# A change to a kernel

A Trainium2 kernel in raw Bass. Each change is traced through the code before it is run; then its result is given, and at the end why.

## The inputs

From the reference program:

~~~python
D_MODEL = 1024
BATCH = 1
SEQ = 512
DEPTH = 1
HEAD_DIM = 64
ROPE_THETA = 10000.0
RMS_EPS = 1e-6
NEG_INF = -1e30
Q_BLOCK = 64
A_HEADS = 8
IDX_HEADS = 8
IDX_DIM = 32
DSA_TOPK_MAX = 256
B_HEADS = 8
B_KV_HEADS = 2
B_GROUP = B_HEADS // B_KV_HEADS
CMP_LEN = 32
CMP_STRIDE = 16
CMP_HIDDEN = 128
SLC_LEN = 64
SLC_TOPN = 16
WINDOW = 512
N_GROUPS = 4
EXPERTS_PER_GROUP = 8
N_EXPERTS = N_GROUPS * EXPERTS_PER_GROUP
TOP_K_INNER = 2
D_EXPERT = 256
MOE_BLOCK = 256
IN_SPLITS = (A_HEADS * HEAD_DIM, HEAD_DIM, HEAD_DIM, IDX_HEADS * IDX_DIM, IDX_DIM, IDX_HEADS,
             B_HEADS * HEAD_DIM, 6 * B_KV_HEADS * HEAD_DIM, 3 * B_HEADS, D_MODEL, D_MODEL)
IN_WIDTH = sum(IN_SPLITS)
SPLIT_POINTS = tuple(int(v) for v in np.cumsum(IN_SPLITS)[:-1])
DEPTH_2 = 2
MIX_WIDTH = D_MODEL
ATT_WIDTH = MIX_WIDTH // 2
FOURIER_WIDTH = MIX_WIDTH - ATT_WIDTH
N_HEADS = 8
HEAD_DIM_2 = ATT_WIDTH // (2 * N_HEADS)
V_HEAD_DIM = 2 * HEAD_DIM_2
N_FGROUPS = 4
Q_BLOCK_2 = 128
def setup_inputs(seed=0):
    out = dict(first_inputs(seed))
    for name, value in second_inputs(seed + 1).items():
        if name != "x":
            out[name + "_2"] = value
    return out
def setup_inputs(seed=0):
    import zlib
    import numpy as np
    out = dict(_drawn_inputs(seed))
    spreads = {}
    factors = {'pe_k': 8.0,
     'b_group': 8.0,
     'b_expert': 8.0,
     'norm_final': 2.699,
     'ln_in_g_2': 5.126,
     'ln_in_b_2': 3.022,
     'subln_g_2': 38.45,
     'b_f_2': 34.529,
     'ln1_g_2': 3.953,
     'ln1_b_2': 3.587,
     'ln2_g_2': 3.871,
     'ln2_b_2': 10.131}
    for name, (base, spread) in spreads.items():
        noise = np.random.default_rng([zlib.crc32(name.encode()), seed]).standard_normal(out[name].shape)
        drawn = base * np.exp(spread * noise) if base else spread * noise
        out[name] = jnp.asarray(drawn.astype(out[name].dtype))
    for name, factor in factors.items():
        out[name] = (out[name] * factor).astype(out[name].dtype)
    return out
~~~

## The kernel

This version passes the check below. Parts that the changes do not touch are left out, as marked.

~~~python
from contextlib import ExitStack
import math
import numpy as np
import concourse.bass as bass
from concourse import mybir
F32 = mybir.dt.float32
F32R = mybir.dt.float32r
I32 = mybir.dt.int32
U32 = mybir.dt.uint32
ALU = mybir.AluOpType
ACT = mybir.ActivationFunctionType
AX = mybir.AxisListType.X
P = 128
S = 512
D = 1024
NT = S // P
# ... lines 17 to 19 left out
NEXP = 32
# ... lines 21 to 26 left out
ALPHA = (2.0 * 2) ** 0.25
RAW = 4
HL = 3
class Queue:
# ... lines 31 to 38 left out
    def wait(self, *toks):
        for t in toks:
            if t is None:
                continue
            if isinstance(t, list):
                self.wait(*t)
            elif self.seen.get(t[0], 0) < t[1]:
                self.seen[t[0]] = t[1]
                self.put(lambda e, t=t: e.wait_ge(t[0], t[1]))
    def do(self, fn, *toks):
        self.wait(*toks)
        self.n += 1
        self.loose = False
        sem = self.sem
        self.put(lambda e: fn(e).then_inc(sem, 1))
        return (sem, self.n)
    def go(self, fn, *toks):
        self.wait(*toks)
        self.loose = True
        self.put(fn)
    def last(self):
        assert not self.loose
        return (self.sem, self.n) if self.n else None
# ... lines 62 to 64 left out
def dma(q, slot, out, in_, *toks):
    q.wait(*toks)
    slot.n += 16
    q.eng.dma_start(out, in_).then_inc(slot.key, 16)
    return (slot.key, slot.n)
# ... lines 70 to 74 left out
        self.pos, self.top = 0, 0
# ... lines 76 to 88 left out
    def f(self, *dims):
        return self.place(F32, *dims)
    def r(self, *dims):
        return self.place(F32R, *dims)
def build_program(nc, io):
    ctx = ExitStack()
    with ctx:
        semnames = []
        def newsem(name):
            semnames.append(name)
            return ctx.enter_context(nc.semaphore("s_" + name))
        V, A, T = Queue(nc.vector, "V"), Queue(nc.scalar, "A"), Queue(nc.tensor, "T")
        G, Y = Queue(nc.gpsimd, "G"), Queue(nc.sync, "Y")
        slots = {}
        def slot(name):
            if name not in slots:
                slots[name] = Slot(newsem("d_" + name))
            return slots[name]
        M = Memory(nc)
        ti = M.place(I32, 96)
        bank = [ctx.enter_context(nc.psum_tensor(f"b{i}", [P, 512], F32)) for i in range(8)]
        pf = [None] * 8
        H2 = nc.dram_tensor("s_h2", [S, D], F32).ap()
        GT = nc.dram_tensor("s_gt", [16, P, S], F32).ap()
        TB = nc.dram_tensor("s_tb", [P * TCOLS, 4], I32).ap()
        Y2 = nc.dram_tensor("s_y2", [2 * S, D], F32).ap()
        def phase(name):
            ends = [q.last() for q in (V, A, T, G)]
            for q in (V, A, T, G):
                q.wait(*[t for t in ends if t and t[0] != q.sem], q.last())
                q.sem, q.n = newsem(f"{q.name}_{name}"), 0
            return ends
        def fr(ap):
            return ap.bitcast(F32)
        phase("init")
        ident = M.f(P)
        zeros = M.f(256)
        mneg = M.f(4)
        eps = M.f(4)
# ... lines 128 to 140 left out
        t_ident = G.do(lambda e: e.affine_select(out=ident, in_=ident, compare_op=ALU.not_equal, fill=1.0, base=0,
                                                 pattern=[[-1, P]], channel_multiplier=1), z0)
# ... lines 143 to 147 left out
        t_eps = G.do(lambda e: e.memset(eps[:, 0:1], -0.5), t_mneg)
        chunks = []
# ... lines 150 to 193 left out
        W = Stream()
# ... lines 195 to 221 left out
        def mm3(b, pairs, start, stop, *toks):
            (xh, xl), (yh, yl) = pairs
            T.wait(*toks)
            T.go(lambda e: e.matmul(b, xh, yh, start=start, stop=False, skip_group_check=True))
            T.go(lambda e: e.matmul(b, xh, yl, start=False, stop=False, skip_group_check=True))
            return T.do(lambda e: e.matmul(b, xl, yh, start=False, stop=stop, skip_group_check=True))
        def gemm_tok(xhi, xlo, kt, ks, width, nblocks, banks, evac, xready, hook=None):
            for j in range(nblocks):
                bs = banks[j % len(banks)]
                for s in range(kt // ks):
                    hi, lo, ready = W.use()
                    for kk in range(ks):
                        k = s * ks + kk
                        for t in range(NT):
                            sl = slice(t * P, t * P + P)
# ... lines 237 to 243 left out
        def gemm_feat(xhi, xlo, kt, banks, fdone, xready, hook=None):
            for s in range(kt // 4):
                hi, lo, ready = W.use()
                for kk in range(4):
                    k = s * 4 + kk
                    for f in range(2):
                        sl = slice(f * P, f * P + P)
                        tk = mm3(bank[banks[f]][:, :], ((hi[:, kk, sl], lo[:, kk, sl]), (xhi[:, k, :], xlo[:, k, :])),
                                 k == 0, k == kt - 1, ready, xready, pf[banks[f]] if k == 0 else None)
                        fdone[f] = tk
# ... lines 254 to 276 stand in the diff
        invf = M.f(32)
        posf = M.f(4)
# ... lines 279 to 282 left out
        PTC = [M.f(512) for _ in range(2)]
        BD = M.f(2, 2, 128)
        AT0 = M.pos
        TM = M.f(4, 1024)
        TM1 = M.pos
        HThi, HTlo = M.r(8, 512), M.r(8, 512)
        HT1 = M.pos
        X = M.f(4, 1024)
        XN = [PJ[:, 0, 0:1024], PJ[:, 1, 0:1024]]
# ... lines 292 to 308 stand in the diff
            dst = PJ[:, t, 448 * j:448 * j + 448]
            if t % 2:
                return V.do(lambda e: e.tensor_copy(dst, b[:, 0:448]), tk)
            return A.do(lambda e: e.activation(dst, b[:, 0:448], ACT.Copy), tk)
        QA, KA, VA, QI, KI, WI, QB, KVB, GB = 0, 512, 576, 640, 896, 928, 936, 1448, 2216
        RTr = [RT[:, i, :].rearrange("p (t d) -> p t d", t=4) for i in range(12)]
        WK = [M.f(3, 512)]
        tp = dma(A, slot("pos"), ti[:, 0:4], io["c_pos"])
# ... lines 317 to 325 left out
        for which, dst, off, add in (("sin", 2, 0.0, 0.0), ("cos", 3, 0.25, math.pi / 2)):
# ... lines 327 to 343 left out
        def rope(E, src, dst, nh, half, cs, sn, tm, *toks):
# ... lines 345 to 351 left out
            for i, (x, y) in enumerate(((x1, c), (x2, s), (x1, s), (x2, c))):
                tk = E.do(lambda e, i=i, x=x, y=y: e.tensor_tensor(tmp[i], x, y, ALU.mult), *toks)
# ... lines 354 to 361 left out
        RL = [TM[:, 2, 0:512], TM[:, 3, 0:512], TM[:, 2, 512:1024], TM[:, 3, 512:1024]]
        rlf = [t_qi] * 4
        AC = WK[0]
        def stack_steps(res, src, n, nrow, b, tmp, tmpfree, out, outfree, mcol, *toks):
            di, d, td = doubled(src, n, nrow // n, *toks)
            yield
            T.wait(pf[b], t_ident, td)
# ... lines 369 to 383 left out
        _, tk_ki = stack(PJ[:, :, KI:KI + 32], 32, 96, 0, hI[0], None, kI, None, 2, t_ki, tproj)
# ... lines 385 to 411 left out
        WA = {qt: AC[:, qt - 1, 0:(qt + 1) * P] for qt in (1, 2, 3)}
        WB = {qt: TM[:, qt - 1, 0:(qt + 1) * P] for qt in (1, 2, 3)}
# ... lines 414 to 428 left out
        GS = [M.f(512) for _ in range(4)]
        gsf = [None] * 4
        W.limit = 20 + 16
        n = 0
        for fp in range(8):
            bs = [(0, 1), (2, 3), (4, 5), (6, 7)][fp % 4]
            fd = [None, None]
            gemm_feat(HThi, HTlo, 8, bs, fd, None, hook=lambda: next(steps, None))
            for f in range(2):
                i = n % 4
                ta = A.do(lambda e, i=i, b=bs[f]: e.activation(GS[i], bank[b][:, :], ACT.Sigmoid), fd[f], gsf[i])
# ... lines 440 to 442 left out
        for _ in steps:
            pass
        phase("cmp")
        for q in (A, V, G):
            q.wait(*gsf)
        M.pos = TM1
# ... lines 449 to 452 left out
        Zt = M.f(16, 64)
        hid = M.f(2, 64)
# ... lines 455 to 457 left out
        wl = [dma(A, slot("w1k"), w1v["k"].rearrange("p a (b c) -> p (a b) c", c=P), io["w1_k"].rearrange("(j p) c -> p j c", p=P)),
              dma(A, slot("w1v"), w1v["v"].rearrange("p a (b c) -> p (a b) c", c=P), io["w1_v"].rearrange("(j p) c -> p j c", p=P)),
              dma(A, slot("w2"), w2[:, 0, :], io["w2_k"]), dma(A, slot("w2"), w2[:, 1, :], io["w2_k"]), dma(A, slot("w2"), w2[:, 2, :], io["w2_v"]),
              dma(A, slot("pe"), peT[:, 0, :], io["pe_k"]), dma(A, slot("pe"), peT[:, 1, :], io["pe_v"])]
        wl = [wl[0], wl[1], wl[4], wl[6]]
        tsg = A.do(lambda e: e.activation(GNS, PJ[:, :, GB:GB + 24], ACT.Sigmoid))
        for hi_, lo_ in VE:
            for x in (hi_, lo_):
                for c in (0, 128):
# ... lines 467 to 472 stand in the diff
                b = kvh
                di, d, td = doubled(PJ[:, :, col + 64 * kvh:col + 64 * kvh + 64], 64, 2)
                T.wait(pf[b], td)
                for t in range(NT):
                    tt = T.do(lambda e, t=t, d=d, b=b: e.transpose(bank[b][:, t * P:t * P + P], d[:, t, :], ident))
                dupf[di] = tt
                x = KV2[kvh]
                V.do(lambda e, x=x, b=b: e.tensor_copy(x[0:64, :], bank[b][0:64, :]), tt, kvf[kvh])
                tv = V.do(lambda e, x=x, b=b: e.tensor_copy(x[64:128, 0:511], bank[b][64:128, 1:512]), tt)
                pf[b] = tv
                z = Zt[:, :, 32 * kvh:32 * kvh + 31]
                pe_b = lambda k: peT[:, s_, k:k + 8].unsqueeze(2).broadcast_to([P, 8, 31])
                s0 = x[:, 0:496].rearrange("p (n j two) -> p j two n", j=8, two=2)[:, :, 0, :]
                s1 = x[:, 16:512].rearrange("p (n j two) -> p j two n", j=8, two=2)[:, :, 0, :]
                V.do(lambda e, z=z, s0=s0, pb=pe_b(0): e.tensor_tensor(z[:, 0:8, :], s0, pb, ALU.add), tv, wl, zf)
                tzv = V.do(lambda e, z=z, s1=s1, pb=pe_b(8): e.tensor_tensor(z[:, 8:16, :], s1, pb, ALU.add), tv)
                kvf[kvh] = tzv
            b = 2
# ... lines 491 to 503 stand in the diff
                    w2d = w2[:, 0:2, :].rearrange("p a b -> p (a b)")
                    tt = T.do(lambda e, kvh=kvh, w2d=w2d: e.matmul(bank[5][:, 32 * kvh:32 * kvh + 31], w2d, hid[:, 0, 32 * kvh:32 * kvh + 31], start=True, stop=True,
                                                                   skip_group_check=True), ta)
                tk0 = V.do(lambda e: e.memset(kcT, 0.0))
                for kvh in range(2):
                    for r in (0, 64):
                        tkc = V.do(lambda e, kvh=kvh: e.tensor_copy(kcT[r:r + 64, kvh, r // 2:r // 2 + 31], bank[5][r:r + 64, 32 * kvh:32 * kvh + 31]), tt, tk0)
                pf[5] = tkc
            else:
                T.wait(pf[6], ta)
                for kvh in range(2):
                    tt = T.do(lambda e, kvh=kvh: e.matmul(bank[6][0:31, 64 * kvh:64 * kvh + 64], hid[:, 1, 32 * kvh:32 * kvh + 31], w2[:, 2, :], start=True, stop=True,
                                                          skip_group_check=True))
# ... lines 517 to 532 left out
        SC = TM[:, 2, :].rearrange("p (t h n) -> p t h n", t=4, h=8)
# ... lines 534 to 537 left out
        for pr in range(4):
            b = pr % 2
            T.wait(pf[b])
# ... lines 541 to 563 left out
        for kvh in range(2):
            b = kvh
            T.wait(pf[b], v)
# ... lines 567 to 577 left out
        M.pos = AT0
        PTb = [(M.r(4, 512), M.r(4, 512))]
        assert M.pos <= TM1
        M.pos = VE1
# ... lines 582 to 588 left out
        M.pos = OAB
        OA = (M.r(4, 512), M.r(4, 512))
        OB = (M.r(4, 512), M.r(4, 512))
        M.pos = ring0
# ... lines 593 to 607 left out
        def prep_kv(i):
# ... lines 609 to 613 left out
            T.wait(pf[b], td)
# ... lines 615 to 651 left out
        def pv_part(bi, kt):
            B_ = branches[bi]
# ... lines 654 to 657 left out
            T.wait(tH[4 * bi + 3])
            started = kt > 0
            if kt == 0 and (B_["first"] or B_["cmp"]):
                T.wait(pf[ob])
# ... lines 662 to 683 left out
        for i in range(NS + 10):
            k = i - 1
            if 0 <= k < NS:
                bi, qt = todo[k]
                B_ = branches[bi]
# ... lines 689 to 730 left out
            if i < NS:
                bi, qt = todo[i]
                B_ = branches[bi]
# ... lines 734 to 743 left out
                T.wait(pf[sb_], tq, kvtok[B_["kv"]])
# ... lines 745 to 749 left out
            if 0 <= k < NS:
# ... lines 751 to 753 left out
                T.wait(pf[tb_], tP[k])
                for kt in range(qt + 1):
                    ef[k % 4] = tT[k] = T.do(lambda e, kt=kt: e.transpose(bank[tb_][:, kt * P:kt * P + P], E[:, kt * P:kt * P + P], ident))
            if pv_here:
                pv_part((i - 9) // 4, (i - 9) % 4)
        phase("merge")
        M.pos = FX
        X1 = M.f(4, 1024)
        X1E = M.pos
        MThi, MTlo = M.r(8, 512), M.r(8, 512)
# ... lines 764 to 770 stand in the diff
            g = GL[i % 2]
            s_ = slot(f"gl{i % 2}")
            dma(A, s_, g[:, 0:2, :], GT[2 * i:2 * i + 2].rearrange("f p n -> p f n"), glf[i % 2])
            glt[i] = dma(A, s_, g[:, 2:4, :], GT[8 + 2 * i:10 + 2 * i].rearrange("f p n -> p f n"))
        load_gates(0)
        load_gates(1)
        for i in range(4):
# ... lines 778 to 781 left out
            for f in range(2):
                ta = V.do(lambda e, f=f, o=o, i=i: e.tensor_tensor(MM[f][:, 0, :], bank[o + f][:, :], GL[i % 2][:, f, :], ALU.mult), fa[f], glt[i])
# ... lines 784 to 788 left out
                th = V.do(lambda e, f=f, k=k: e.tensor_copy(MThi[:, k, :], MM[f][:, 0, :]), tc)
                tl = V.do(lambda e, f=f, k=k: e.tensor_tensor(MTlo[:, k, :], MM[f][:, 0, :], fr(MThi[:, k, :]), ALU.subtract), th)
# ... lines 791 to 793 left out
        tx = [dma(A, slot("x"), X1, io["x"].rearrange("(t p) n -> p t n", p=P))]
# ... lines 795 to 798 left out
        M.pos = X1E
        HThi, HTlo = M.r(8, 512), M.r(8, 512)
        XN = [M.f(1024) for _ in range(2)]
        gB = M.f(1024)
        st = M.f(16)
        scr = M.f(1024)
        wr = M.f(8, 36)
        wrh, wrl = M.r(8, 36), M.r(8, 36)
        br = M.f(36)
        tg = dma(A, slot("g"), gB, io["norm_ffn"].partition_broadcast(P))
        twr = [dma(A, slot("wr"), wr[:, :, 0:4], io["w_group"].rearrange("(k p) n -> p k n", p=P)),
# ... lines 810 to 834 stand in the diff
        UT = M.f(128)
        ON = M.f(128)
# ... lines 837 to 885 left out
        T.wait(pf[6], pf[7], v, gu, go_)
# ... lines 887 to 946 left out
        G.wait(t_fill, v)
# ... lines 948 to 969 left out
        for j in range(NOVER):
            v = V.do(lambda e, j=j: e.scalar_tensor_tensor(out=OI[:, j, 0:8], in0=OE[:, j:j + 1].to_broadcast([P, 8]), scalar=1024.0, in1=IOF[:, 0:8], op0=ALU.mult, op1=ALU.add), v)
            v = V.do(lambda e, j=j: e.scalar_tensor_tensor(out=OI[:, j, 8:10], in0=OE[:, j:j + 1].to_broadcast([P, 2]), scalar=256.0, in1=IOF[:, 8:10], op0=ALU.mult, op1=ALU.add), v)
        OIi = M.f(8, 10).bitcast(I32)
        t_oi = V.do(lambda e: e.tensor_copy(OIi[:, 0:NOVER, :], OI[:, 0:NOVER, :]), v)
        XG = [M.f(1024) for _ in range(2)]
        XT = [(M.r(8, 128), M.r(8, 128)) for _ in range(2)]
        SG = [M.f(256) for _ in range(2)]
        AT = [(M.r(2, 128), M.r(2, 128)) for _ in range(2)]
        YS = [M.f(1024) for _ in range(2)]
# ... lines 980 to 986 stand in the diff
            s_ = slot(f"xg{i}")
            G.wait(xgf[i], t_tab, t_h2)
            s_.n += 16
            G.put(lambda e: e.indirect_dma_start(XG[i], None, H2, bass.IndirectOffsetOnAxis(TAB[:, c, 0:1].bitcast(U32), 0),
                                                 bounds_check=S - 1, oob_is_err=False).then_inc(s_.key, 16))
            gtok[c] = (s_.key, s_.n)
        tyall = []
        def tokens_in(c):
            i = c % 2
            hi, lo = XT[i]
            for g in range(2):
                b = 4 + g
                T.wait(pf[b], gtok[c])
                for k in range(4):
                    tt = T.do(lambda e, k=k, g=g, b=b: e.transpose(bank[b][:, k * P:k * P + P], XG[i][:, (4 * g + k) * P:(4 * g + k + 1) * P], ident))
                pv = bank[b][:, :].rearrange("p (k n) -> p k n", k=4)
                h, l = hi[:, 4 * g:4 * g + 4, :], lo[:, 4 * g:4 * g + 4, :]
                th = A.do(lambda e, h=h, pv=pv: e.activation(h, pv, ACT.Copy), tt, xtf[i])
                tl = V.do(lambda e, h=h, l=l, pv=pv: e.tensor_tensor(l, pv, fr(h), ALU.subtract), th)
# ... lines 1006 to 1008 left out
        def expert(c, getw, xready):
            i = c % 2
            hi, lo = XT[i]
            b = i
            for s_ in range(4):
                wh, wl_, ready, done = getw()
# ... lines 1015 to 1019 left out
            ta = A.do(lambda e: e.activation(SG[i], bank[i][:, 0:256], ACT.Silu), tk, sgf[i])
# ... lines 1021 to 1024 left out
            T.wait(pf[b], tv)
# ... lines 1026 to 1047 left out
            G.wait(ty1)
            s_.n += 16
            G.put(lambda e: e.indirect_dma_start(Y2, bass.IndirectOffsetOnAxis(TAB[:, c, 1:2].bitcast(U32), 0), YS[i], None,
                                                 bounds_check=2 * S - 1, oob_is_err=False).then_inc(s_.key, 16))
# ... lines 1052 to 1073 left out
        for q in (V, A, G):
            q.wait(*ysf)
        wg_rows = io["w_gate_up"].rearrange("e k n -> (e k) n")
        wd_rows = io["w_down"].rearrange("e k n -> (e k) n")
        OW = [M.f(2, 512) for _ in range(2)]
        OWR = [(M.r(2, 512), M.r(2, 512)) for _ in range(2)]
        owf = [[None, None], [None, None]]
        now = [0]
        def over_w(j):
            s = [0]
            def get():
# ... lines 1085 to 1087 left out
                G.wait(owf[i][0], t_oi)
# ... lines 1089 to 1102 left out
                hi, lo = OWR[i]
                th = A.do(lambda e: e.activation(hi, OW[i], ACT.Copy), (sl_.key, sl_.n), owf[i][1])
                tl = V.do(lambda e: e.tensor_tensor(lo, OW[i], fr(hi), ALU.subtract), th)
                owf[i][0] = tl
                vw = lambda x: x.rearrange("p a b -> p (a b)").rearrange("p (a b) -> p a b", a=a_)
                def done(tk):
                    owf[i][1] = tk
                return vw(hi), vw(lo), [th, tl], done
            return get
# ... lines 1112 to 1117 stand in the diff
        gather(NEXP)
        gather(NEXP + 1)
        for j in range(NOVER):
            c = NEXP + j
# ... lines 1122 to 1127 left out
        for q in engines:
            q.wait(*[t for t in ends if t], *ysf)
        for q in engines:
            kept, q.kept = q.kept, None
            with q.eng.If(many[q.name] > 0):
                for fn in kept:
                    fn(q.eng)
            q.seen = seen[q.name]
# ... lines 1136 to 1187 stand in the diff
        sel8 = M.f(4, 128)
        TOE = M.f(896)
        lamb = M.f(8)
        LPm = M.f(4, 32)
# ... lines 1192 to 1197 stand in the diff
            for hh in range(2):
                tbo = G.do(lambda e, pr=pr, hh=hh: e.memset(bdo[64 * hh:64 * hh + 64, pr, 2 * pr + hh:2 * pr + hh + 1], 1.0 / 64), G.last())
        tse = G.do(lambda e: e.memset(sel8[0:8, :, :], 1.0), tbo)
        sv = sel8[0:8, :, :].rearrange("p r (h d) -> p r h d", h=2)
        tse = G.do(lambda e: e.affine_select(out=sv, in_=sv, compare_op=ALU.is_equal, fill=0.0, base=0,
                                             pattern=[[-2, 4], [-1, 2], [0, 64]], channel_multiplier=1), tse)
        tio = G.do(lambda e: e.iota(TOE.bitcast(I32), pattern=[[-1, 896]], base=384, channel_multiplier=1))
# ... lines 1205 to 1210 stand in the diff
            HThi, HTlo = M.r(8, 512), M.r(8, 512)
            CT0 = M.pos
            CThi, CTlo = M.r(8, 512), M.r(8, 512)
            CT1 = M.pos
            tlp = dma(A, slot("lp"), LPm, io["lam_params_2"][l].partition_broadcast(P))
            tsg_ = dma(A, slot("sg"), subg[:, 0:1], io["subln_g_2"][l])
            tbf = dma(A, slot("bf"), bfc[:, 0:4], io["b_f_2"][l])
            v = V.do(lambda e: e.tensor_tensor(LPm[:, 0:4:2, :], LPm[:, 0:4:2, :], LPm[:, 1:4:2, :], ALU.mult), tlp)
            v = V.do(lambda e: e.tensor_reduce(lamb[:, 0:2], LPm[:, 0:4:2, :], AX, ALU.add), v)
            a = A.do(lambda e: e.activation(lamb[:, 2:4], lamb[:, 0:2], ACT.Exp), v)
# ... lines 1221 to 1228 stand in the diff
            wfR = (M.r(4, 128), M.r(4, 128))
            c1 = M.f(256)
            wf = M.f(4, 128)
            tc1 = dma(A, slot("c1"), c1, io["c_c128"])
            twf = dma(A, slot("wf"), wf, io["w_f_2"][l].rearrange("g c d -> c g d"))
            v = V.do(lambda e: e.tensor_copy(C1s[0], c1), tc1)
# ... lines 1235 to 1241 stand in the diff
                return V.do(lambda e: e.tensor_tensor(lo, b, fr(hi), ALU.subtract), th)
            for fp in range(2):
                fd = [None, None]
                bs = (4, 5) if fp == 0 else (6, 7)
                gemm_feat(HThi, HTlo, 8, bs, fd, tht)
# ... lines 1247 to 1250 left out
            for g in range(4):
                for t2 in range(2):
                    b = n % 4
                    n += 1
                    for tt_ in range(2):
                        t = 2 * t2 + tt_
                        sl = slice(t * P, t * P + P)
# ... lines 1258 to 1260 left out
            for cs_ in range(2):
                for s_ in range(2):
                    hi, lo, ready = W.use()
# ... lines 1264 to 1272 left out
            for g in range(4):
                tk = mm3(bank[g][:, :], ((wfR[0][:, g, :], wfR[1][:, g, :]), (uT[0][:, g, :], uT[1][:, g, :])), True, True, tu[g], twf, pf[g])
                bias = bfc[:, g:g + 1]
# ... lines 1276 to 1300 left out
            OO = M.f(4, 512)
            sm2 = M.f(4, 16)
            SQ = [QK[:, t, 0:512] for t in range(NT)]
# ... lines 1304 to 1327 left out
            def pv_part(h, kt):
# ... lines 1329 to 1331 left out
                T.wait(tH[4 * h + 3])
                if hh == 0 and kt == 0:
                    T.wait(pf[OBK])
# ... lines 1335 to 1342 left out
            for i in range(-6, NS + 9):
# ... lines 1344 to 1394 left out
                if 0 <= k < NS:
                    T.wait(pf[TBK[k % 2]], tE[k])
                    for kt in range(4):
                        ef[k % 4] = tT[k] = T.do(lambda e: e.transpose(bank[TBK[k % 2]][:, kt * P:kt * P + P], Eb[k % 4][:, 0, kt * P:kt * P + P], ident))
                part(i + 5)
                part(i + 5)
                if (i + 3) % 4 == 0 and (i + 3) // 4 < 8:
                    h = (i + 3) // 4
# ... lines 1403 to 1414 stand in the diff
                    k = k0 + kk
                    for t in range(NT):
                        sl = slice(t * P, t * P + P)
                        b = 4 + t - 4 * j
                        tk = mm3(bank[b][:, :], ((CThi[:, k, sl], CTlo[:, k, sl]), (hi[:, kk, :], lo[:, kk, :])), first and kk == 0, last and kk == 1,
                                 ready, ready_rows.get(k), pf[b] if first and kk == 0 else None)
                        if last and kk == 1:
# ... lines 1422 to 1425 left out
            for pr in range(4):
                ta = A.do(lambda e: e.activation(SQ[pr], OO[:, pr, :], ACT.Square), too)
# ... lines 1428 to 1439 left out
            for pr in range(4):
# ... lines 1441 to 1443 left out
                a = A.do(lambda e: e.activation(CThi[:, pr, :], OO[:, pr, :], ACT.Copy), v)
                rows[pr] = V.do(lambda e: e.tensor_tensor(CTlo[:, pr, :], OO[:, pr, :], fr(CThi[:, pr, :]), ALU.subtract), a)
            wo_chunk(0, 0, False, False, rows)
            wo_chunk(0, 2, False, True, rows)
            tg1 = [dma(A, slot("lg"), gB, io["ln1_g_2"][l:l + 1, :].rearrange("a n -> (a n)").partition_broadcast(P)),
# ... lines 1449 to 1455 stand in the diff
            FAh, FAl = M.r(22, 512), M.r(22, 512)
            gB, bB = M.f(1024), M.f(1024)
            SL = [M.f(512) for _ in range(2)]
# ... lines 1459 to 1467 stand in the diff
                fa, fb = [None, None], [None, None]
                gemm_feat(HThi, HTlo, 8, (o, o + 1), fa, tht)
                s2 = []
                for f in range(2):
                    k = f
                    ta = A.do(lambda e, k=k, b=o + f: e.activation(SL[k], bank[b][:, :], ACT.Silu), fa[f], slf[k])
                    pf[o + f] = ta
                    s2.append((k, ta))
                gemm_feat(HThi, HTlo, 8, (o + 2, o + 3), fb, tht)
                for f in range(2):
                    k, ta = s2[f]
                    u = UP[f]
                    tv = V.do(lambda e, k=k, b=o + 2 + f, u=u: e.tensor_tensor(u, bank[b][:, :], SL[k], ALU.mult), fb[f], ta, upf[f])
                    pf[o + 2 + f] = tv
                    slf[k] = tv
                    th = A.do(lambda e, u=u, i=i, f=f: e.activation(FAh[:, 2 * i + f, :], u, ACT.Copy), tv)
# ... lines 1484 to 1494 stand in the diff
        "w_in_2", "lam_params_2", "subln_g_2", "w_f_2", "b_f_2", "w_o_2", "ln1_g_2", "ln1_b_2", "w_gu_2", "w_down_2", "ln2_g_2",
        "ln2_b_2", "c_cos", "c_sin", "c_c128"]
def constants():
    inv = (10000.0 ** (-np.arange(32, dtype=np.float64) / 32)).astype(np.float32)
    s = np.arange(S)
    w = 2 * np.pi * ((s[:, None] * s[None, :]) % S) / S
# ... lines 1501 to 1521 left out
def kernel(**inputs):
# ... lines 1523 to 1526 left out
    io = {n: nc.dram_tensor("in_" + n, a.shape, mybir.dt.from_np(a.dtype), kind="ExternalInput").ap() for n, a in arrays.items()}
    io["out"] = nc.dram_tensor("out_y", (S, D), F32, kind="ExternalOutput").ap()
# ... lines 1529 to 1531 left out
~~~

## The check

Each version is built for the chip and then run in the instruction-level simulator with its race detector on. The run must end, and the outputs must be finite and agree with the reference within bounds. A version can fail by a data race, a semaphore race, a deadlock, NaN or inf, wrong values, a read of memory that it has not written, or a refusal by the build. The simulator fills memory that was never written with NaN and refuses most reads of bytes that still belong to an earlier tile.

## Change 1, to the kernel above

~~~diff
--- before.py
+++ after.py
@@ -254,23 +254,61 @@
                 W.used_by(tk)
                 if hook:
                     hook()
-        def turn(src, t, hi, lo, bs, *toks):
-            for g in range(2):
-                b = bs[g]
-                T.wait(pf[b], t_ident, *toks)
-                for k in range(4):
-                    tt = T.do(lambda e, k=k, g=g, b=b: e.transpose(bank[b][:, k * P:k * P + P], src[:, (4 * g + k) * P:(4 * g + k + 1) * P], ident))
-                pv = bank[b][:, :].rearrange("p (k n) -> p k n", k=4)
-                h, l = hi[:, 4 * g:4 * g + 4, t * P:t * P + P], lo[:, 4 * g:4 * g + 4, t * P:t * P + P]
-                th = A.do(lambda e, h=h, pv=pv: e.activation(h, pv, ACT.Copy), tt)
-                tl = V.do(lambda e, h=h, l=l, pv=pv: e.tensor_tensor(l, pv, fr(h), ALU.subtract), th)
-                pf[b] = tl
-            return tt, tl
-        def rms_rows(x, st, scr, toks):
-            for t in range(NT):
-                ta = A.do(lambda e, t=t: e.activation(scr, x[:, t, :], ACT.Square, accum_out=st[:, 8 + t:9 + t]), toks, A.last())
-            tv = V.do(lambda e: e.tensor_scalar(st[:, 4:8], st[:, 8:12], 1.0 / D, 1e-6, ALU.mult, ALU.add), ta)
-            return G.do(lambda e: e.tensor_tensor(st[:, 0:4], st[:, 4:8], eps[:, 0:1].to_broadcast([P, 4]), ALU.pow), tv, t_eps)
+        def skew(n, *stages):
+            for i in range(n + len(stages) - 1):
+                for k, f in enumerate(stages):
+                    if 0 <= i - k < n:
+                        f(i - k)
+        def turning(src, hi, lo, ready, done, banks=(0, 1, 2, 3)):
+            def flip(t):
+                for g in range(2):
+                    b = banks[2 * (t % 2) + g]
+                    T.wait(pf[b], t_ident, ready[t])
+                    for k in range(4):
+                        tt = T.do(lambda e: e.transpose(bank[b][:, k * P:k * P + P], src(t)[:, (4 * g + k) * P:(4 * g + k + 1) * P], ident))
+                    done[t] = (tt, None)
+            def halve(t):
+                for g in range(2):
+                    b = banks[2 * (t % 2) + g]
+                    pv = bank[b][:, :].rearrange("p (k n) -> p k n", k=4)
+                    h, l = hi[:, 4 * g:4 * g + 4, t * P:t * P + P], lo[:, 4 * g:4 * g + 4, t * P:t * P + P]
+                    th = A.do(lambda e: e.activation(h, pv, ACT.Copy), done[t][0])
+                    pf[b] = tl = V.do(lambda e: e.tensor_tensor(l, pv, fr(h), ALU.subtract), th)
+                done[t] = (done[t][0], tl)
+            return flip, halve
+        def rms_stages(x, st, scr, ready, rs):
+            sqd = [None] * NT
+            def square(t):
+                sqd[t] = A.do(lambda e: e.activation(scr, x[:, t, :], ACT.Square, accum_out=st[:, 8 + t:9 + t]), ready[t], A.last())
+            def root(t):
+                tv = V.do(lambda e: e.tensor_scalar(st[:, 4 + t:5 + t], st[:, 8 + t:9 + t], 1.0 / D, 1e-6, ALU.mult, ALU.add), sqd[t])
+                rs[t] = G.do(lambda e: e.tensor_tensor(st[:, t:t + 1], st[:, 4 + t:5 + t], eps[:, 0:1], ALU.pow), tv, t_eps)
+            return square, root
+        def ln_stages(x, gb, bb, ln, ready, gtoks, out, half0=False):
+            bn = ln[:, 0:48].rearrange("p (t s w) -> p t s w", t=4, s=2)
+            mv = ln[:, 48:56].rearrange("p (t w) -> p t w", t=4)
+            rs, nm = ln[:, 56:60], ln[:, 60:64]
+            tk = {}
+            def stats(t):
+                v = None
+                for s_ in ((1,) if half0 else (0, 1)):
+                    v = V.do(lambda e: e.bn_stats(bn[:, t, s_, :], x[:, t, 512 * s_:512 * s_ + 512]), ready[t])
+                v = V.do(lambda e: e.bn_aggr(mv[:, t, :], bn[:, t, :, :].rearrange("p s w -> p (s w)")), v)
+                v = V.do(lambda e: e.tensor_scalar(nm[:, t:t + 1], mv[:, t, 1:2], 1e-5, None, ALU.add), v)
+                tk[t] = G.do(lambda e: e.tensor_tensor(rs[:, t:t + 1], nm[:, t:t + 1], eps[:, 0:1], ALU.pow), v, t_eps)
+            def apply(t):
+                v = V.do(lambda e: e.tensor_scalar(nm[:, t:t + 1], mv[:, t, 0:1], rs[:, t:t + 1], -1.0, ALU.mult, ALU.mult), tk[t])
+                tk[t] = A.do(lambda e: e.activation(x[:, t, :], x[:, t, :], ACT.Identity, bias=nm[:, t:t + 1], scale=rs[:, t:t + 1]), v)
+            def gain(t):
+                tk[t] = V.do(lambda e: e.tensor_tensor(x[:, t, :], x[:, t, :], gb, ALU.mult), tk[t], gtoks)
+            def offset(t):
+                g = G.do(lambda e: e.tensor_tensor(x[:, t, 0:384], x[:, t, 0:384], bb[:, 0:384], ALU.add), tk[t], gtoks)
+                v = V.do(lambda e: e.tensor_tensor(x[:, t, 384:1024], x[:, t, 384:1024], bb[:, 384:1024], ALU.add), tk[t])
+                out[t] = [g, v]
+            return stats, apply, gain, offset
+        def ln_half0(x, ln, t, tok):
+            bn = ln[:, 0:48].rearrange("p (t s w) -> p t s w", t=4, s=2)
+            return V.do(lambda e: e.bn_stats(bn[:, t, 0, :], x[:, t, 0:512]), tok)
         FX = M.pos
         PJ = M.f(4, 2240)
         RT = M.f(12, 128)
@@ -292,17 +330,17 @@
         gB = PJ[:, 2, 0:1024]
         st = M.f(16)
         scr = PJ[:, 3, 0:1024]
-        tx = dma(A, slot("x"), X, io["x"].rearrange("(t p) n -> p t n", p=P))
+        xv = io["x"].rearrange("(t p) n -> p t n", p=P)
+        tx = [dma((A, Y)[t % 2], slot(f"x{t}"), X[:, t, :], xv[:, t, :]) for t in range(NT)]
         tg = dma(A, slot("g"), gB, io["norm_mix"].partition_broadcast(P))
         W.limit = 20
         for _ in range(RAW):
             W.load()
-        tr_ = rms_rows(X, st, scr, [tx])
-        xf = [None, None]
-        for t in range(NT):
-            tn = V.do(lambda e, t=t: e.scalar_tensor_tensor(out=XN[t % 2], in0=X[:, t, :], scalar=st[:, t:t + 1], in1=gB,
-                                                            op0=ALU.mult, op1=ALU.mult), tr_, tg, xf[t % 2])
-            xf[t % 2], tht = turn(XN[t % 2], t, HThi, HTlo, (2 * (t % 2), 2 * (t % 2) + 1), tn)
+        rs_, nrm, done = [None] * NT, [None] * NT, [None] * NT
+        def scale1(t):
+            nrm[t] = V.do(lambda e: e.scalar_tensor_tensor(out=XN[t % 2], in0=X[:, t, :], scalar=st[:, t:t + 1], in1=gB,
+                                                           op0=ALU.mult, op1=ALU.mult), rs_[t], tg, done[t - 2][0] if t > 1 else None)
+        skew(NT, *rms_stages(X, st, scr, tx, rs_), scale1, *turning(lambda t: XN[t % 2], HThi, HTlo, nrm, done))
         phase("proj")
         M.pos = HT1
         def ev_proj(j, t, b, tk):
@@ -467,6 +505,7 @@
                     tz = V.do(lambda e, x=x, c=c: e.tensor_copy(x[:, :, c:c + 64], zeros.rearrange("p (a b) -> p a b", a=4)), t_zero)
         kvf = [None, None]
         zf = None
+        tz31 = V.do(lambda e: e.memset(Zt[:, :, 31:32], 0.0))
         tbd = None
         for s_, (nm, col) in enumerate((("k", KVB), ("v", KVB + 128))):
             for kvh in range(2):
@@ -491,13 +530,9 @@
             T.wait(pf[b], tzv, wl)
             for j in range(16):
                 wj = w1v[nm].rearrange("p a (b c) -> p (a b) c", c=P)[:, j, :]
-                for kvh in range(2):
-                    th = T.do(lambda e, j=j, wj=wj, kvh=kvh: e.matmul(bank[3 + kvh][:, 0:31], wj, Zt[:, j, 32 * kvh:32 * kvh + 31], start=j == 0, stop=j == 15,
-                                                                      skip_group_check=True), pf[3 + kvh] if j == 0 else None)
+                th = T.do(lambda e: e.matmul(bank[3][:, 0:63], wj, Zt[:, j, 0:63], start=j == 0, stop=j == 15), pf[3] if j == 0 else None, tz31)
             zf = th
-            for kvh in range(2):
-                ta = A.do(lambda e, s_=s_, kvh=kvh: e.activation(hid[:, s_, 32 * kvh:32 * kvh + 31], bank[3 + kvh][:, 0:31], ACT.Silu), th)
-                pf[3 + kvh] = ta
+            pf[3] = ta = A.do(lambda e: e.activation(hid[:, s_, 0:63], bank[3][:, 0:63], ACT.Silu), th)
             if nm == "k":
                 T.wait(pf[5])
                 for kvh in range(2):
@@ -764,7 +799,7 @@
         GL = [M.f(4, 512) for _ in range(2)]
         MM = [M.f(2, 512) for _ in range(2)]
         assert M.pos <= OAB
-        W.limit = 36 + 8 + 8
+        W.limit = len(chunks)
         glf = [None, None]
         glt = {}
         def load_gates(i):
@@ -810,25 +845,26 @@
                dma(A, slot("wr"), wr[:, :, 4:36], io["w_expert"].rearrange("(k p) n -> p k n", p=P))]
         tbr = [dma(A, slot("br"), br[:, 0:4], io["b_group"].partition_broadcast(P)),
                dma(A, slot("br"), br[:, 4:36], io["b_expert"].partition_broadcast(P))]
-        tr_ = rms_rows(X1, st, scr, [])
-        xf = [None, None]
-        for t in range(NT):
-            tn = V.do(lambda e, t=t: e.scalar_tensor_tensor(out=XN[t % 2], in0=X1[:, t, :], scalar=st[:, t:t + 1], in1=gB,
-                                                            op0=ALU.mult, op1=ALU.mult), tr_, tg, xf[t % 2])
-            t1, tht = turn(XN[t % 2], t, HThi, HTlo, (2 * (t % 2), 2 * (t % 2) + 1), tn)
-            t2 = dma(G, slot(f"h2{t % 2}"), H2[t * P:t * P + P, :], XN[t % 2], tn)
-            xf[t % 2] = [t1, t2]
-        t_h2 = [xf[0][1], xf[1][1]]
+        rs_, nrm, done, th2 = [None] * NT, [None] * NT, [None] * NT, [None] * NT
+        def scale2(t):
+            nrm[t] = V.do(lambda e: e.scalar_tensor_tensor(out=XN[t % 2], in0=X1[:, t, :], scalar=st[:, t:t + 1], in1=gB,
+                                                           op0=ALU.mult, op1=ALU.mult), rs_[t], tg, [done[t - 2][0], th2[t - 2]] if t > 1 else None)
+            th2[t] = dma(Y, slot(f"h2{t % 2}"), H2[t * P:t * P + P, :], XN[t % 2], nrm[t])
+        skew(NT, *rms_stages(X1, st, scr, [None] * NT, rs_), scale2, *turning(lambda t: XN[t % 2], HThi, HTlo, nrm, done))
+        t_h2 = [th2[2], th2[3]]
+        tht = [done[t][1] for t in range(NT)]
         t1 = V.do(lambda e: e.tensor_copy(wrh, wr), twr[1])
         t1 = V.do(lambda e: e.tensor_tensor(wrl, wr, fr(wrh), ALU.subtract), t1)
         LG = M.f(4, 36)
+        LT_ = M.f(512)
+        for k in range(8):
+            tk = mm3(bank[4][0:36, :], ((wrh[:, k, :], wrl[:, k, :]), (HThi[:, k, :], HTlo[:, k, :])), k == 0, k == 7, tht, t1, pf[4] if k == 0 else None)
+        pf[4] = ta = A.do(lambda e: e.activation(LT_[0:36, :], bank[4][0:36, :], ACT.Copy), tk)
+        T.wait(ta, pf[5])
         for t in range(NT):
-            b = 4 + t % 2
-            sl = slice(t * P, t * P + P)
-            for k in range(8):
-                tk = mm3(bank[b][:, 0:36], ((HThi[:, k, sl], HTlo[:, k, sl]), (wrh[:, k, :], wrl[:, k, :])), k == 0, k == 7, tht, t1, pf[b] if k == 0 else None)
-            pf[b] = V.do(lambda e, t=t, b=b: e.tensor_tensor(LG[:, t, :], bank[b][:, 0:36], br, ALU.add), tk, tbr[1])
-        tlg = pf[b]
+            tt = T.do(lambda e: e.transpose(bank[5][:, 64 * t:64 * t + 36], LT_[0:36, t * P:t * P + P], ident[0:36, 0:36]))
+        tlg = pf[5] = V.do(lambda e: e.tensor_tensor(LG, bank[5][:, 0:256].rearrange("p (t n) -> p t n", t=4)[:, :, 0:36],
+                                                     br.unsqueeze(1).broadcast_to([P, 4, 36]), ALU.add), tt, tbr[1])
         RS = M.f(16, 128)
         s4 = M.f(24, 4)
         IO32 = M.f(32)
@@ -980,7 +1016,6 @@
         xz = [G.do(lambda e, x=x: e.memset(x, 0.0)) for x in XG]
         xgf, ysf = list(xz), [None, None]
         xtf, atf, sgf = [None, None], [None, None], [None, None]
-        W.limit = W.used + 6 * NEXP
         gtok = {}
         def gather(c):
             i = c % 2
@@ -1112,6 +1147,7 @@
         engines = (V, A, T, G)
         novr = ti[0:1, 60:61]
         seen = {q.name: dict(q.seen) for q in engines}
+        rows_out = list(ysf)
         many = {q.name: q.eng.value_load(novr, min_val=0, max_val=NOVER) for q in engines}
         for q in engines:
             q.kept = []
@@ -1136,52 +1172,8 @@
             q.sem, q.n = newsem(f"{q.name}_join"), 1
             q.eng.sem_inc(q.sem, 1)
         pf[:] = [None] * 8
-        phase("final")
+        Y.wait(*phase("final"), *rows_out)
         M.pos = X1E
-        st = M.f(16)
-        YA = [M.f(1024) for _ in range(2)]
-        yf = [None, None]
-        n = 0
-        v = None
-        for k in range(2):
-            for t in range(NT):
-                i = n % 2
-                ty = dma(A, slot(f"ya{i}"), YA[i], Y2[k * S + t * P:k * S + t * P + P, :], yf[i])
-                yf[i] = V.do(lambda e, i=i, t=t: e.tensor_tensor(X1[:, t, :], X1[:, t, :], YA[i], ALU.add), ty, v if k else None)
-                n += 1
-        tsum = V.last()
-        gB = M.f(1024)
-        bB = M.f(1024)
-        scr = M.f(1024)
-        tg = dma(A, slot("g"), gB, io["norm_final"].partition_broadcast(P))
-        tr_ = rms_rows(X1, st, scr, [tsum])
-        for t in range(NT):
-            tn = V.do(lambda e, t=t: e.scalar_tensor_tensor(out=X1[:, t, :], in0=X1[:, t, :], scalar=st[:, t:t + 1], in1=gB, op0=ALU.mult, op1=ALU.mult), tr_, tg)
-        tg2 = dma(A, slot("lg"), gB, io["ln_in_g_2"].partition_broadcast(P), tn)
-        tb2 = dma(A, slot("lb"), bB, io["ln_in_b_2"].partition_broadcast(P))
-        def layernorm(x, gb, bb, ln, toks, gtoks):
-            bn = ln[:, 0:48].rearrange("p (t s w) -> p t s w", t=4, s=2)
-            mv = ln[:, 48:56].rearrange("p (t w) -> p t w", t=4)
-            rs = ln[:, 56:60]
-            outs = []
-            for t in range(NT):
-                for s_ in range(2):
-                    v = V.do(lambda e, t=t, s_=s_: e.bn_stats(bn[:, t, s_, :], x[:, t, 512 * s_:512 * s_ + 512]), toks[t])
-            for t in range(NT):
-                v2 = V.do(lambda e, t=t: e.bn_aggr(mv[:, t, :], bn[:, t, :, :].rearrange("p s w -> p (s w)")), v)
-            v = V.do(lambda e: e.tensor_scalar(ln[:, 60:64], mv[:, :, 1], 1e-5, None, ALU.add), v2)
-            g = G.do(lambda e: e.tensor_tensor(rs, ln[:, 60:64], eps[:, 0:1].to_broadcast([P, 4]), ALU.pow), v)
-            for t in range(NT):
-                v = V.do(lambda e, t=t: e.tensor_scalar(x[:, t, :], x[:, t, :], mv[:, t, 0:1], rs[:, t:t + 1], ALU.subtract, ALU.mult), g)
-                v = V.do(lambda e, t=t: e.tensor_tensor(x[:, t, :], x[:, t, :], gb, ALU.mult), v, gtoks)
-                v = V.do(lambda e, t=t: e.tensor_tensor(x[:, t, :], x[:, t, :], bb, ALU.add), v)
-                outs.append(v)
-            return outs
-        lnb = M.f(64)
-        touts = layernorm(X1, gB, bB, lnb, [tn] * 4, [tg2, tb2])
-        phase("lay")
-        M.pos = X1E
-        Hs = X1
         lnb = M.f(64)
         small = M.f(64)
         bdo = M.f(4, 8)
@@ -1192,6 +1184,30 @@
         subg = M.f(4)
         bfc = M.f(8)
         LAY = M.pos
+        st = small[:, 0:16]
+        HThi, HTlo = M.r(8, 512), M.r(8, 512)
+        YA = [M.f(1024) for _ in range(8)]
+        gF, gB, bB = M.f(1024), M.f(1024), M.f(1024)
+        scr = M.f(1024)
+        tya = {}
+        for t in range(NT):
+            for k in range(2):
+                tya[t, k] = dma((A, Y)[k], slot(f"ya{t}{k}"), YA[2 * t + k], Y2[k * S + t * P:k * S + t * P + P, :])
+        tgf = dma(A, slot("g"), gF, io["norm_final"].partition_broadcast(P))
+        tgl = [dma(A, slot("lg"), gB, io["ln_in_g_2"].partition_broadcast(P)),
+               dma(A, slot("lb"), bB, io["ln_in_b_2"].partition_broadcast(P))]
+        tsum, rs_, nrm, out_, done = ([None] * NT for _ in range(5))
+        def pair(t):
+            tsum[t] = G.do(lambda e: e.tensor_tensor(YA[2 * t], YA[2 * t], YA[2 * t + 1], ALU.add), tya[t, 0], tya[t, 1])
+        def total(t):
+            tsum[t] = V.do(lambda e: e.tensor_tensor(X1[:, t, :], X1[:, t, :], YA[2 * t], ALU.add), tsum[t])
+        def scale3(t):
+            nrm[t] = V.do(lambda e: e.scalar_tensor_tensor(out=X1[:, t, :], in0=X1[:, t, :], scalar=st[:, t:t + 1], in1=gF,
+                                                           op0=ALU.mult, op1=ALU.mult), rs_[t], tgf)
+        skew(NT, pair, total, *rms_stages(X1, st, scr, tsum, rs_), scale3, *ln_stages(X1, gB, bB, lnb, nrm, tgl, out_),
+             *turning(lambda t: X1[:, t, :], HThi, HTlo, out_, done))
+        phase("lay")
+        Hs = X1
         g0 = G.do(lambda e: e.memset(bdo, 0.0))
         g0b = G.do(lambda e: e.memset(sel8, 0.0))
         for pr in range(4):
@@ -1205,6 +1221,8 @@
         v = V.do(lambda e: e.tensor_copy(TOE, TOE.bitcast(I32)), tio)
         ttoe = V.do(lambda e: e.scalar_tensor_tensor(out=TOE, in0=TOE, scalar=-1.0, in1=TOE, op0=ALU.mult, op1=ALU.max), v)
         SC32 = 32.0 ** -0.5
+        ov = io["out"].rearrange("(t p) n -> p t n", p=P)
+        tout = []
         for l in range(2):
             lam_init = 0.8 - 0.6 * math.exp(-0.3 * l)
             M.pos = LAY
@@ -1221,8 +1239,7 @@
             v = V.do(lambda e: e.tensor_tensor(lamb[:, 4:5], lamb[:, 3:4], lamb[:, 2:3], ALU.subtract), a)
             tlam = V.do(lambda e, li=lam_init: e.tensor_scalar(lamb[:, 5:6], lamb[:, 4:5], -li, None, ALU.add), v)
             tsub = V.do(lambda e, li=lam_init: e.tensor_scalar(subg[:, 1:2], subg[:, 0:1], 1.0 - li, None, ALU.mult), tsg_)
-            for t in range(NT):
-                _, tht = turn(Hs[:, t, :], t, HThi, HTlo, (2 * (t % 2), 2 * (t % 2) + 1))
+            tht = None
             uT = (M.r(4, 512), M.r(4, 512))
             AB = (M.r(4, 4, 256), M.r(4, 4, 256))
             C1s = (M.r(256), M.r(256))
@@ -1235,7 +1252,6 @@
             tc1 = V.do(lambda e: e.tensor_tensor(C1s[1], c1, fr(C1s[0]), ALU.subtract), v)
             v = V.do(lambda e: e.tensor_copy(wfR[0], wf), twf)
             twf = V.do(lambda e: e.tensor_tensor(wfR[1], wf, fr(wfR[0]), ALU.subtract), v)
-            W.limit = W.used + 4 + 4 + 12
             tu = {}
             def halves(b, hi, lo, tk, *toks):
                 th = A.do(lambda e: e.activation(hi, b, ACT.Copy), tk, *toks)
@@ -1403,12 +1419,13 @@
                     tbias[h] = A.do(lambda e: e.activation(AB2[h % 2], TOE, ACT.Copy, scale=2.0 ** (-8.0 * (h + 1) / 8)), ttoe, abf[h % 2])
                 if 9 <= i:
                     pv_part((i - 9) // 4, (i - 9) % 4)
-            W.limit = W.used + 8
             hadd = {}
             def ev_res(j, t, b, tk):
                 d = Hs[:, t, 512 * j:512 * j + 512]
-                hadd[t] = V.do(lambda e: e.scalar_tensor_tensor(out=d, in0=d, scalar=ALPHA, in1=b[:, :], op0=ALU.mult, op1=ALU.add), tk)
-                return hadd[t]
+                hadd[t] = tk = V.do(lambda e: e.scalar_tensor_tensor(out=d, in0=d, scalar=ALPHA, in1=b[:, :], op0=ALU.mult, op1=ALU.add), tk)
+                if j == 0:
+                    ln_half0(Hs, lnb, t, tk)
+                return tk
             def wo_chunk(j, k0, first, last, ready_rows):
                 hi, lo, ready = W.use()
                 for kk in range(2):
@@ -1449,7 +1466,8 @@
                    dma(A, slot("lb"), bB, io["ln1_b_2"][l:l + 1, :].rearrange("a n -> (a n)").partition_broadcast(P))]
             for n_, k in enumerate((4, 6, 0, 2)):
                 wo_chunk(1, k, n_ == 0, n_ == 3, rows)
-            tl1 = layernorm(Hs, gB, bB, lnb, [hadd[t] for t in range(4)], tg1)
+            out_, done = [None] * NT, [None] * NT
+            skew(NT, *ln_stages(Hs, gB, bB, lnb, hadd, tg1, out_, True), *turning(lambda t: Hs[:, t, :], HThi, HTlo, out_, done, (4, 5, 6, 7)))
             phase(f"ffn{l}")
             M.pos = LAY
             HThi, HTlo = M.r(8, 512), M.r(8, 512)
@@ -1459,9 +1477,7 @@
             UP = [M.f(512) for _ in range(2)]
             tg1 = [dma(A, slot("lg"), gB, io["ln2_g_2"][l:l + 1, :].rearrange("a n -> (a n)").partition_broadcast(P)),
                    dma(A, slot("lb"), bB, io["ln2_b_2"][l:l + 1, :].rearrange("a n -> (a n)").partition_broadcast(P))]
-            for t in range(NT):
-                _, tht = turn(Hs[:, t, :], t, HThi, HTlo, (2 * (t % 2), 2 * (t % 2) + 1))
-            W.limit = W.used + 44 + 22
+            tht = None
             slf, upf = [None] * 2, [None] * 2
             for i in range(11):
                 o = 4 * (i % 2)
@@ -1484,11 +1500,14 @@
                     tl = G.do(lambda e, u=u, i=i, f=f: e.tensor_tensor(FAl[:, 2 * i + f, :], u, fr(FAh[:, 2 * i + f, :]), ALU.subtract), th)
                     upf[f] = tl
             gemm_tok(FAh, FAl, 22, 2, 512, 2, [(0, 1, 2, 3), (4, 5, 6, 7)], ev_res, tl)
-            tl2 = layernorm(Hs, gB, bB, lnb, [hadd[t] for t in range(4)], tg1)
+            out_, done = [None] * NT, [None] * NT
+            lns = ln_stages(Hs, gB, bB, lnb, hadd, tg1, out_, True)
+            if l == 0:
+                skew(NT, *lns, *turning(lambda t: Hs[:, t, :], HThi, HTlo, out_, done))
+            else:
+                skew(NT, *lns, lambda t: tout.append(dma(Y, slot(f"out{t}"), ov[:, t, :], Hs[:, t, :], out_[t])))
             phase(f"end{l}")
-        ov = io["out"].rearrange("(t p) n -> p t n", p=P)
-        tout = dma(Y, slot("out"), ov, Hs, tl2)
-        Y.wait(tout)
+        Y.wait(*tout)
         assert W.used == len(chunks), (W.used, len(chunks))
 _INS = ["x", "c_pos", "c_invf", "norm_mix", "w_in", "pe_k", "w1_k", "w2_k", "pe_v", "w1_v", "w2_v", "w_br_a", "w_br_b", "w_out",
         "norm_ffn", "w_group", "b_group", "w_expert", "b_expert", "w_gate_up", "w_down", "norm_final", "ln_in_g_2", "ln_in_b_2",
~~~

### Trace

1. Hunks, in order.
- Helpers: `turn` and `rms_rows` give way to `skew`, `turning` (banks 0-3 or 4-7, `pf`), `rms_stages` (`st`, `scr`), `ln_stages` and `ln_half0` (`lnb`).
- Input: four loads on slots `x0..x3` from A and Y; the first norm is skewed.
- `tz31` zeroes `Zt[:, :, 31:32]`.
- One 63-column matmul chain into bank 3 replaces two chains into banks 3 and 4.
- `W.limit = len(chunks)`; four later limit lines are removed.
- Second norm skewed; `H2` stores move to Y; router logits go through bank 4 `[0:36, 512]`, `LT_` and bank 5.
- `rows_out`; Y waits on `phase("final")`.
- Final block: eight `YA`, slots `ya{t}{k}`, `HThi/HTlo` placed at `LAY`, `st = small[:, 0:16]`.
- Layers: transposes move behind each layernorm, `tht = None`, `ev_res` adds `ln_half0`, stores on `out0..3`.

2. First skew. Stage k of tile t is emitted at i = t+k: square 0, root 1, scale 2, flip 3, halve 4. Is `XN[t % 2]` overwritten while being transposed? `scale1(2)` at i=4 waits `done[0][0]`, set by `flip(0)` at i=3; `scale1(3)` at i=5 waits on `flip(1)` from i=4. That token is the eighth transpose. The Trainium skill, "PSUM — Partial Sum Buffer", states that matmuls complete in program order, so it covers all eight. `flip(2)` at i=5 takes banks 0,1 and waits `pf[b]`, set by `halve(0)` at i=4; `flip(3)` takes 2,3 after `halve(1)`. In `halve`, V reads a bank only after `th`, so A and V never share one.

3. `rms_stages`. `scr` rewrites are chained by `A.last()`. Column `8+t` goes A to V by `sqd[t]`, column `4+t` V to G by `tv`, column `t` G to V by `rs_[t]`. The four loads each own a slot, reaching 16. The new lambdas bind late; `put` is left out, but printed lines such as `T.do(lambda e: e.transpose(bank[TBK[k % 2]]...kt...` already need immediate emission, and no new lambda lies in the `kept` stretch.

4. Compression. The matmul reads `Zt[:, j, 0:63]`. Columns 0:31 and 32:63 come from the `z` writes, covered by `T.wait(pf[b], tzv, wl)`; column 31 comes from the memset and `tz31` is waited. Column 63 stays unread. `start=j == 0` opens and `stop=j == 15` closes one group per `nm`; the "v" chain waits `pf[3]`, the Silu of "k". Later reads of `hid` use 0:31 and 32:63, both written.

5. `H2`. Slot `h20` takes t=0 then t=2. Can 16 be met by the wrong DMA? `scale2(2)` waits `th2[0]` (16) and the t=2 store waits `nrm[2]`, so only one is in flight. `t_h2` holds 32 on both slots, which includes t=0 and t=1. Every Y wait names a token emitted earlier in the program, so no cycle forms.

6. Router. Stationary `wrh[:, k, :]` is [128, 36], moving is [128, 512], and the output `[0:36, 512]` fills one bank from partition 0. It waits `tht` (four V tokens, each behind its A copy), `t1` and `pf[4]`. The Trainium skill, "PSUM — Partial Sum Buffer", notes that float32r matmuls force the full column group; whether 36 stationary columns draw a refusal it does not say. The transposes take [36, 128] with `ident[0:36, 0:36]` to columns 0, 64, 128 and 192, each 36 wide, after `T.wait(ta, pf[5])`. V reads exactly those columns after `tt`. `LT_` adds 2 KiB.

7. Final loads. The removed block had A load `YA` after `phase("final")`. Y is new here and waits the four join tokens plus `rows_out`, the scatters of the regular experts. Overflow scatters are waited by `q.wait(..., *ysf)` inside the `If`, ahead of each join increment. A had `q.wait(*ysf)` already. Above `LAY` the block takes 32 + 32 + 16 = 80 KiB, less than the 32 + 88 KiB of the FFN phase at the same base.

8. Final skew. `pair(t)` waits both loads; `total(t)` waits G; `square(t)` reads `tsum[t]` one trip later, when it holds V's token. `scale3` overwrites `X1` after `rs_[t]`, which descends from the square that read it. In `ln_stages`, `nm` is written by V, read by G, then rewritten by V only after `tk[t]`. A applies after `v`; `gain` waits A and `gtoks`. `offset` splits columns 0:384 (G) and 384:1024 (V), both after `gain`, and `flip` waits the pair. The value is x·rs − mean·rs, the same as before up to rounding.

9. `ln_half0`. `wo_chunk(0, ...)` ends before `wo_chunk(1, ...)`, so j=0 supplies `bn[:, t, 0, :]`, waiting `tk`. Its token is dropped, but it still counts on `V.sem`; `bn_aggr` waits a higher count on that semaphore. `hadd[t]` holds the j=1 token when `stats` runs. After `w_o`, j=0 used banks 4+t and j=1 banks t, so turning on 4-7 meets the earlier group; after `gemm_tok`, j=0 used 0-3, the default. The lines that store `pf` from `ev_res` are left out.

10. Moved reads of `HThi/HTlo`. With `tht = None`, order comes from `phase("lay")`, `phase(f"ffn{l}")` and `phase("end0")`, each joining V, A, T and G. Addresses match: all three placements are the first `M.r(8, 512)` pair at `LAY`. Are the bytes written under the name that reads them? Each reader calls `M.r` afresh, and the writer used the earlier result. Whether `place` returns views of one tensor or a new tensor per call is in lines 76-88, left out. The place of ln1's `gB/bB` relative to `HThi` is left out as well.

11. `W.limit`. Prefetch now crosses phases. The printed reuse `M.pos = ring0` precedes the merge, where the limit opens. `Stream` and the layer attention placements are left out. Old tokens stay valid, since `phase` takes new semaphores and resets none. The `If` body draws weights from `over_w`, not from `W`.

12. Output. Store t waits `out_[t]` on its own slot, and `Y.wait(*tout)` ends the program after all four. Slots grow by about thirteen.

13. Weighing. Every printed hazard closes on a wait, and no printed line gives a certain fault. The riskiest new access is the read of `HThi` in `gemm_feat` with `tht = None`; its order is closed by the `phase` joins and its address by `M.pos = LAY`. The open risks lie in unseen lines: a stale-name read if `place` makes new tensors, then a build refusal of the 36-column float32r operand, then ring or `gB` overlap. On the printed lines the version is expected to pass.

Verdict before the run: it passes the check (chance of passing: 57 in 100).

### Result

The version read memory that it had not written, or went out of bounds.

~~~text
RuntimeError: Attempt to read data for sbuf tensor m156_11758 (id: 162) accessed memory that's potentially conflicting with
  - m142_11492 (line 78, 
~~~

## Trying a fix

Step 10 asked about this and left it open. The message, cut after `(line 78, `, says a read through m156 met bytes of m142. After the first `HThi`, the final block places `HTlo`, eight `YA`, `gF`, `gB`, `bB` and `scr`; the layer's `HThi` is the fourteenth placement after it, so 142 + 14 = 156. `turning` in the final skew writes m142, and layer 0 calls `M.r` again before `gemm_feat` reads. Moving the transposes ahead of that placement set it off. The ffn placement repeats the slip, and so does layer 1. A repair must read under the writer's name: place the pair once and only step `M.pos` past it.

~~~diff
--- before.py
+++ after.py
@@ -1187,4 +1187,5 @@
         st = small[:, 0:16]
         HThi, HTlo = M.r(8, 512), M.r(8, 512)
+        LAYH = M.pos
         YA = [M.f(1024) for _ in range(8)]
         gF, gB, bB = M.f(1024), M.f(1024), M.f(1024)
@@ -1227,5 +1228,5 @@
             lam_init = 0.8 - 0.6 * math.exp(-0.3 * l)
             M.pos = LAY
-            HThi, HTlo = M.r(8, 512), M.r(8, 512)
+            M.pos = LAYH
             CT0 = M.pos
             CThi, CTlo = M.r(8, 512), M.r(8, 512)
@@ -1471,5 +1472,5 @@
             phase(f"ffn{l}")
             M.pos = LAY
-            HThi, HTlo = M.r(8, 512), M.r(8, 512)
+            M.pos = LAYH
             FAh, FAl = M.r(22, 512), M.r(22, 512)
             gB, bB = M.f(1024), M.f(1024)
~~~

All four hand-overs, into layer 0, both ffn phases and layer 1, now write and read one pair of tensors. `LAYH` equals the old end address, so no space total changes, and the `phase` joins order the accesses. The main risk is one the first fault may hide: left-out lines may lay ln1's `gB` and `bB` over `HThi`, which the moved transposes now fill while `gain` and `offset` still read them. Passing is somewhat more likely than not. Chance of passing: 66 in 100.

The patched version passed the check.

The run confirms that one pair of tensors for writer and reader satisfies the check, and that the feared overlap of ln1's `gB` and `bB` raised no complaint. It does not test each removed placement alone. By the printed lines, addresses and order stay as they were, so the patch only quiets the check; the patched version was not run on a chip. It gives up no overlap and no part of the change.

## Why change 1 failed

The deciding rule comes from the check and the message: bytes count as written only for the tensor that wrote them, even where another begins at the same address. Before the change, the `turn` calls after the layer and FFN placements filled each new pair before `gemm_feat` read it. Likely only the checker objects: the start addresses match and `phase("lay")` orders the read after the writes (chip not run).

The trace in hindsight. Step 10 reached the place: "Each reader calls `M.r` afresh, and the writer used the earlier result." It rightly noted that `place` is left out. Step 13 then went wrong in what it concluded from sentences that hold for order and address alone: "its order is closed by the `phase` joins and its address by `M.pos = LAY`", and "Every printed hazard closes on a wait". It named the stale-name read first among the open risks, yet forecast a pass over it.

The printed text leaned the other way. The check refuses most reads of bytes that still belong to an earlier tile. After the change, the layer and FFN placements had no writer before their first reader.

The other numbers recount correctly: 80 KiB, 32 + 88 KiB, thirteen slots. The lesser risks named (36-column float32r operand, ring or `gB` overlap) stand untouched in the patched version, which built and ran in the simulator; the chip was not run.

To carry over. When a change moves the write of a buffer ahead of a point where the allocator position is reset and the buffer is placed again, check that reader and writer hold the result of the same placement call; an equal address and a barrier do not satisfy the simulator's ownership check.
